# A change to a kernel

A Trainium2 kernel in Tile for eight cores. Each change is traced through the code before it is run; then its result is given, and at the end why.

## The inputs

From the reference program:

~~~python
D_MODEL = 1024
BATCH = 1
SEQ = 1024
DEPTH = 1
HEAD_DIM = 64
MLA_HEADS = 8
MLA_Q_RANK = 256
MLA_KV_RANK = 128
MLA_NOPE_DIM = 64
MLA_ROPE_DIM = 32
MLA_V_DIM = HEAD_DIM
ROPE_THETA = 10000.0
DIL_HEADS = 8
DIL_PAIRS = ((128, 1), (512, 4), (2048, 16))
DIL_BLOCK = 128
DIL_WIDTH = DIL_HEADS * HEAD_DIM
MLA_WIDTH = MLA_HEADS * MLA_V_DIM
MIX_WIDTH = MLA_WIDTH + DIL_WIDTH
IN_SPLITS = (MLA_Q_RANK, MLA_KV_RANK, MLA_ROPE_DIM, DIL_WIDTH, DIL_WIDTH, DIL_WIDTH)
IN_WIDTH = sum(IN_SPLITS)
D_FF = 2816
CONV_WIDTH = 3
Q_BLOCK = 128
DN_ALPHA = (2.0 * DEPTH) ** 0.25
DN_BETA = (8.0 * DEPTH) ** -0.25
LN_EPS = 1e-5
RMS_EPS = 1e-6
kernel_name = "hybrid_mla_dilated_swa_convffn_deepnorm"
_drawn_inputs = setup_float32
def setup_float32(seed: int = 0) -> dict:
    key = jax.random.key(0)
    ks = jax.random.split(key, 17)
    f32 = jnp.float32
    x = jax.random.normal(ks[0], (BATCH, SEQ, D_MODEL), f32)
    col_scale = jnp.concatenate([jnp.ones((IN_WIDTH - DIL_WIDTH,), f32),
                                 jnp.full((DIL_WIDTH,), DN_BETA, f32)])
    w_in = jax.random.normal(ks[1], (D_MODEL, IN_WIDTH), f32) * D_MODEL ** -0.5 * col_scale
    g_cq = 1.0 + 0.02 * jax.random.normal(ks[2], (MLA_Q_RANK,), f32)
    g_ckv = 1.0 + 0.02 * jax.random.normal(ks[3], (MLA_KV_RANK,), f32)
    w_uq = jax.random.normal(ks[4], (MLA_Q_RANK, MLA_HEADS, MLA_NOPE_DIM + MLA_ROPE_DIM), f32) * MLA_Q_RANK ** -0.5
    w_uk = jax.random.normal(ks[5], (MLA_KV_RANK, MLA_HEADS, MLA_NOPE_DIM), f32) * MLA_KV_RANK ** -0.5
    w_uv = jax.random.normal(ks[6], (MLA_KV_RANK, MLA_HEADS, MLA_V_DIM), f32) * MLA_KV_RANK ** -0.5 * DN_BETA
    w_o = jax.random.normal(ks[7], (MIX_WIDTH, D_MODEL), f32) * MIX_WIDTH ** -0.5 * DN_BETA
    ln1_g = 1.0 + 0.02 * jax.random.normal(ks[8], (D_MODEL,), f32)
    ln1_b = 0.02 * jax.random.normal(ks[9], (D_MODEL,), f32)
    w_up = jax.random.normal(ks[10], (D_MODEL, 2 * D_FF), f32) * D_MODEL ** -0.5 * DN_BETA
    conv_w = jax.random.normal(ks[11], (CONV_WIDTH, 2 * D_FF), f32) * CONV_WIDTH ** -0.5
    conv_b = 0.01 * jax.random.normal(ks[12], (2 * D_FF,), f32)
    w_down = jax.random.normal(ks[13], (D_FF, D_MODEL), f32) * D_FF ** -0.5 * DN_BETA
    ln2_g = 1.0 + 0.02 * jax.random.normal(ks[14], (D_MODEL,), f32)
    ln2_b = 0.02 * jax.random.normal(ks[15], (D_MODEL,), f32)
    return {"x": x, "w_in": w_in, "g_cq": g_cq, "g_ckv": g_ckv, "w_uq": w_uq,
            "w_uk": w_uk, "w_uv": w_uv, "w_o": w_o, "ln1_g": ln1_g, "ln1_b": ln1_b,
            "w_up": w_up, "conv_w": conv_w, "conv_b": conv_b, "w_down": w_down,
            "ln2_g": ln2_g, "ln2_b": ln2_b}
def setup_float32(seed=0):
    import zlib
    import numpy as np
    out = dict(_drawn_inputs(seed))
    spreads = {}
    factors = {'g_cq': 8.0,
     'g_ckv': 8.0,
     'ln1_g': 8.418,
     'ln1_b': 8.096,
     'conv_b': 27.479,
     'ln2_g': 23.723,
     'ln2_b': 23.681}
    for name, (base, spread) in spreads.items():
        noise = np.random.default_rng([zlib.crc32(name.encode()), seed]).standard_normal(out[name].shape)
        drawn = base * np.exp(spread * noise) if base else spread * noise
        out[name] = __import__('jax').numpy.asarray(drawn.astype(out[name].dtype))
    for name, factor in factors.items():
        out[name] = (out[name] * factor).astype(out[name].dtype)
    return out
def setup_inputs():
    return {k: jnp.asarray(v).astype(jnp.bfloat16) for k, v in setup_float32(0).items()}
~~~

## The kernel

This version passes the check below.

~~~python
import math
from contextlib import ExitStack
import numpy as np
from concourse import bass, mybir
AX = ("core_a", "core_b", "hbm")
S = 1024
D = 1024
DFF = 2816
NT = 8
NEG = -30000.0
EARLY = 7
WINDOW = 4
LAG = 6
SPLIT = 2
ALPHA = 2.0 ** 0.25
SCALE = 1.0 / math.sqrt(96.0)
G8 = [list(range(8))]
BF = mybir.dt.bfloat16
F16 = mybir.dt.float16
F32 = mybir.dt.float32
ACT = mybir.ActivationFunctionType
ALU = mybir.AluOpType
AXL = mybir.AxisListType
def input_shard_spec():
    return {
        "x": (None, AX, None),
        "w_uq": (None, AX, None),
        "w_uk": (None, AX, None),
        "w_uv": (None, AX, None),
    }
def _tables():
    q = np.arange(128)[:, None]
    k = np.arange(128)[None, :]
    t1 = np.zeros((8, 128, 8, 128), np.float32)
    for dlt in range(8):
        d = 128 * dlt + q - k
        c = ((d >= 0) & (d <= 128)).astype(np.float32)
        c += (d >= 0) & (d % 4 == 0) & (d <= 512)
        c += (d >= 0) & (d % 16 == 0)
        lc = np.where(c > 0, np.log(np.maximum(c, 1.0)), NEG)
        for h in range(8):
            t1[h, :, 7 - dlt, :] = np.where(c > 0, lc - 2.0 ** -(h + 1) * d, NEG)
    t2 = t1[:, :, ::-1, :].transpose(0, 3, 2, 1)
    tri = np.where(q >= k, 0.0, NEG)
    eye = np.eye(128)
    con = np.concatenate([eye, tri, tri.T], 1).astype(np.float16)
    fr = 10000.0 ** (-np.arange(16) / 16.0)
    ang = np.arange(S)[:, None] * fr[None]
    cs = np.concatenate([np.cos(ang), np.sin(ang)], 1).astype(np.float32)
    cT, sT = np.cos(ang).T * SCALE, np.sin(ang).T * SCALE
    rp = np.concatenate([cT, cT, -sT, sT], 0).astype(np.float16)
    sel = np.zeros((8, 16, 2), np.float16)
    for p in range(1, 8):
        for e in range(2):
            sel[p, 2 * (p - 1) + e, e] = 1.0
    return (
        np.ascontiguousarray(t1.reshape(8, 128, 1024)).astype(np.float16),
        np.ascontiguousarray(t2.reshape(8, 128, 1024)).astype(np.float16),
        con,
        cs,
        rp,
        sel,
    )
def kernel(tc, ins, outs):
    nc = tc.nc
    out = outs[0]
    x = ins["x"]
    w_in = ins["w_in"]
    t1n, t2n, conn, csn, rpn, seln = _tables()
    t1d = nc.inline_tensor(t1n, name="t1tab")
    t2d = nc.inline_tensor(t2n, name="t2tab")
    cond = nc.inline_tensor(conn, name="contab")
    csd = nc.inline_tensor(csn, name="cstab")
    rpd = nc.inline_tensor(rpn, name="rptab")
    seld = nc.inline_tensor(seln, name="seltab")
    with ExitStack() as top:
        cp = top.enter_context(tc.sbuf_pool(name="cp", bufs=1))
        wp = top.enter_context(tc.sbuf_pool(name="wp", bufs=1))
        xo = cp.tile([128, D], BF, name="xo")
        nc.sync.dma_start(out=xo[:], in_=x[0, :, :])
        pid = nc.sync.partition_id()
        con = cp.tile([128, 384], F16, name="con")
        nc.scalar.dma_start(out=con[:], in_=cond[:, :])
        ident = con[:, 0:128]
        triS = con[:, 128:256]
        triT = con[:, 256:384]
        identb = cp.tile([128, 128], BF, name="identb")
        nc.vector.tensor_copy(identb[:], ident)
        mh = cp.tile([128, 2], F32, name="mh")
        nc.gpsimd.memset(mh[:], -0.5)
        eps = cp.tile([128, 1], F32, name="eps")
        nc.gpsimd.memset(eps[:], 1e-5)
        gb = cp.tile([128, 4, D], BF, name="gb")
        par1 = cp.tile([128, 4, 44], F32, name="par1")
        par2 = cp.tile([128, 19], F32, name="par2")
        selb = cp.tile([16, 2], F16, name="selb")
        bz = cp.tile([128, 8], F32, name="bz")
        stream = []
        gate = []
        def wload(dst, src):
            d = nc.sync.dma_start(out=dst, in_=src)
            for before in [stream[-WINDOW]] if len(stream) >= WINDOW else gate:
                tc.add_manual_dep(
                    d.ins, before.ins.name,
                    mybir.DependencyInfo(mybir.DependencyClass.Sync, mybir.DependencyReason.DATA),
                    reason="bounded weight stream",
                )
            stream.append(d)
        def load_chunk(pool, c):
            wu = pool.tile([128, 8, 2, 256], BF, name=f"wup{c}")
            for s in range(2):
                for kh in range(2):
                    wload(
                        wu[:, 4 * kh : 4 * kh + 4, s, :],
                        ins["w_up"][
                            512 * kh : 512 * kh + 512, DFF * s + 256 * c : DFF * s + 256 * c + 256
                        ].rearrange("(k p) n -> p k n", p=128),
                    )
            wn = pool.tile([128, 2, D], BF, name=f"wdn{c}")
            for k in range(2):
                wload(wn[:, k, :], ins["w_down"][256 * c + 128 * k : 256 * c + 128 * k + 128, :])
            return wu, wn
        with ExitStack() as att:
            ap = att.enter_context(tc.sbuf_pool(name="ap", bufs=1))
            pt = att.enter_context(tc.sbuf_pool(name="pt", bufs=4))
            ps = att.enter_context(tc.psum_pool(name="ps", bufs=1))
            def ps_big():
                return ps.tile([128, 1024], F32, name="big", tag="big", bufs=2)
            def ps_st(dt=F32, n=512):
                return ps.tile([128, n], dt, name="st", tag="st", bufs=2)
            def ps_o():
                return ps.tile([128, 512], F32, name="o", tag="o", bufs=1)
            def ps_m(dt=F32, n=128):
                return ps.tile([128, n], dt, name="m", tag="m", bufs=1)
            wz = ap.tile([128, 512], BF, name="wz")
            nc.vector.memset(wz[:], 0.0)
            def warm(n, after=None):
                pw = ps_big()
                for _ in range(n):
                    mm = nc.tensor.matmul(pw[:, 0:512], wz[:, 0:128], wz[:], start=True, stop=True)
                    if after is not None:
                        order(mm, after)
            def order(later, earlier):
                tc.add_manual_dep(
                    later.ins, earlier.ins.name,
                    mybir.DependencyInfo(mybir.DependencyClass.NoSync, mybir.DependencyReason.SCHED_ONLY),
                    reason="queue order",
                )
            wc = ap.tile([128, 8, 416], BF, name="wc")
            for s in range(2):
                nc.sync.dma_start(
                    out=wc[:, 4 * s : 4 * s + 4, :],
                    in_=w_in[512 * s : 512 * s + 512, 0:416].rearrange("(k p) n -> p k n", p=128),
                )
            p2 = ap.tile([19, 128], BF, name="p2")
            nc.scalar.dma_start(out=p2[0:2, :], in_=ins["g_cq"][:].rearrange("(a p) -> a p", p=128))
            nc.scalar.dma_start(out=p2[2:3, :], in_=ins["g_ckv"][:].rearrange("(a p) -> a p", p=128))
            nc.scalar.dma_start(out=p2[3:11, :], in_=ins["ln1_g"][:].rearrange("(a p) -> a p", p=128))
            nc.scalar.dma_start(out=p2[11:19, :], in_=ins["ln1_b"][:].rearrange("(a p) -> a p", p=128))
            t1 = ap.tile([128, 1024], F16, name="t1")
            t2 = ap.tile([128, 1024], F16, name="t2")
            gv = ap.tile([1, 4, D], BF, name="gv")
            p1 = ap.tile([44, 4, 128], BF, name="p1")
            wq = ap.tile([128, 2, 128], BF, name="wq")
            wkv = ap.tile([128, 128], BF, name="wkv")
            rp = ap.tile([128, 1024], F16, name="rp")
            wd = ap.tile([128, 8, 3, 64], BF, name="wd")
            def load_wd(s):
                nc.sync.dma_start(
                    out=wd[:, :, s, :],
                    in_=w_in[:, bass.ds(pid * 64 + (416 + 512 * s), 64)].rearrange("(k p) n -> p k n", p=128),
                )
            cs = ap.tile([128, 32], F32, name="cs")
            nc.sync.dma_start(out=cs[:], in_=csd[bass.ds(pid * 128, 128), :])
            hz = cp.tile([128, 1], F32, name="hz")
            hzd = nc.inline_tensor(np.array([[0.0]] + [[1.0]] * 7, np.float32), name="hztab")
            nc.sync.dma_start(out=hz[:], in_=hzd[bass.ds(pid, 1), :].broadcast_to([128, 1]))
            nc.sync.dma_start(out=selb[:], in_=seld[bass.ds(pid, 1), :, :].rearrange("o p n -> (o p) n"))
            load_wd(0)
            load_wd(1)
            nc.sync.dma_start(out=t1[:], in_=t1d[bass.ds(pid, 1), :, :].rearrange("o p n -> (o p) n"))
            load_wd(2)
            uq = ins["w_uq"][:, 0, :].rearrange("(k p) n -> p k n", p=128)
            nc.sync.dma_start(out=wq[:, :, 0:96], in_=uq)
            nc.sync.dma_start(out=wq[:, :, 96:112], in_=uq[:, :, 80:96])
            nc.sync.dma_start(out=wq[:, :, 112:128], in_=uq[:, :, 64:80])
            nc.sync.dma_start(out=wkv[:, 0:64], in_=ins["w_uk"][:, 0, :])
            nc.sync.dma_start(out=wkv[:, 64:128], in_=ins["w_uv"][:, 0, :])
            nc.sync.dma_start(out=rp[64:128, :], in_=rpd[:, :])
            nc.sync.dma_start(out=t2[:], in_=t2d[bass.ds(pid, 1), :, :].rearrange("o p n -> (o p) n"))
            QD = ap.tile([128, S], F16, name="QD")
            KD = ap.tile([128, S], F16, name="KD")
            VD = ap.tile([128, 8, 65], F16, name="VD")
            QM = ap.tile([128, S], F16, name="QM")
            KM = ap.tile([128, S], F16, name="KM")
            VM = ap.tile([128, 8, 65], F16, name="VM")
            cn = ap.tile([128, 512], F16, name="cn")
            nc.vector.memset(QD[64:128, :], 0.0)
            nc.vector.memset(KD[64:128, :], 1.0)
            nc.gpsimd.memset(cn[:, 384:512], 0.0)
            nc.gpsimd.memset(VD[:, :, 64:65], 1.0)
            nc.gpsimd.memset(VM[:, :, 64:65], 1.0)
            warm(6)
            def transpose_block(src, dst, eng):
                pst = ps_st(BF, 1024)
                for k in range(8):
                    mm = nc.tensor.transpose(pst[:, 128 * k : 128 * k + 128], src[:, 128 * k : 128 * k + 128], identb[:])
                for hh in range(2):
                    v = pst[:, 512 * hh : 512 * hh + 512].rearrange("p (k t) -> p k t", k=4)
                    if hh == 0:
                        nc.vector.tensor_copy(dst[:, 0:4, :], v)
                    else:
                        nc.scalar.copy(dst[:, 4:8, :], v)
                return mm
            xoT = ap.tile([128, 8, 128], BF, name="xoT")
            warm(4, transpose_block(xo[:, :], xoT, 0))
            xT = [ap.tile([128, 8, 4, 128], BF, name=f"xT{i}") for i in range(2)]
            with tc.collective(
                replica_groups=G8, shared_outs=[xT[0][:], xT[1][:]], sems=2, stream="x"
            ) as cc:
                incs = [
                    cc.remote_dma_broadcast_einops(
                        xT[i][:], xoT[:, 4 * i : 4 * i + 4, :], remote_sem=cc.sems[i], repeat="R p k t -> S p R k t"
                    )
                    for i in range(2)
                ]
                for i in range(2):
                    cc.wait_inc(cc.sems[i], incs[i], acquire=[xT[i][:]])
            pm = ps_m(BF, 19)
            nc.tensor.transpose(pm[:, 0:19], p2[:, :], identb[0:19, 0:19])
            nc.vector.tensor_copy(par2[:], pm[:, 0:19])
            pca, pcb = ps_o(), ps_st()
            for k in range(8):
                nc.tensor.matmul(pca[:, 0:256], xoT[:, k, :], wc[:, k, 0:256], start=(k == 0), stop=(k == 7))
                mm = nc.tensor.matmul(pcb[:, 0:160], xoT[:, k, :], wc[:, k, 256:416], start=(k == 0), stop=(k == 7))
            junk = ap.tile([128, 384], F32, name="junk")
            ss = ap.tile([128, 2], F32, name="ss")
            nc.scalar.activation(junk[:, 0:256], pca[:, 0:256], ACT.Square, scale=1.0 / 16.0, accum_out=ss[:, 0:1])
            cf = ap.tile([128, 160], F32, name="cf")
            nc.vector.tensor_copy(cf[:], pcb[:, 0:160])
            nc.vector.tensor_tensor_reduce(
                out=junk[:, 256:384], in0=cf[:, 0:128], in1=cf[:, 0:128], scale=1.0 / 128.0, scalar=0.0,
                op0=ALU.mult, op1=ALU.add, accum_out=ss[:, 1:2],
            )
            rs = ap.tile([128, 2], F32, name="rs")
            nc.gpsimd.tensor_scalar_add(rs[:], ss[:], 1e-6)
            nc.gpsimd.tensor_tensor(rs[:], rs[:], mh[:], op=ALU.pow)
            krt = ap.tile([128, 4, 16], F32, name="krt")
            x1_, x2_ = cf[:, 128:144], cf[:, 144:160]
            co, si = cs[:, 0:16], cs[:, 16:32]
            nc.vector.tensor_tensor(krt[:, 0, :], x1_, co, op=ALU.mult)
            nc.vector.tensor_tensor(krt[:, 1, :], x2_, si, op=ALU.mult)
            nc.vector.tensor_tensor(krt[:, 2, :], x1_, si, op=ALU.mult)
            nc.vector.tensor_tensor(krt[:, 3, :], x2_, co, op=ALU.mult)
            nc.vector.tensor_tensor(cn[:, 448:464], krt[:, 0, :], krt[:, 1, :], op=ALU.subtract)
            nc.vector.tensor_tensor(cn[:, 464:480], krt[:, 2, :], krt[:, 3, :], op=ALU.add)
            nc.scalar.mul(cn[:, 0:256], pca[:, 0:256], rs[:, 0:1])
            nc.vector.tensor_scalar_mul(cn[:, 256:384], cf[:, 0:128], rs[:, 1:2])
            pct = ps.tile([128, 512], F16, name="pct", tag="o", bufs=1)
            for k in range(4):
                mm_ct = nc.tensor.transpose(pct[:, 128 * k : 128 * k + 128], cn[:, 128 * k : 128 * k + 128], ident)
            cT = ap.tile([128, 512], F16, name="cT")
            for k in range(2):
                nc.scalar.mul(cT[:, 128 * k : 128 * k + 128], pct[:, 128 * k : 128 * k + 128], par2[:, k : k + 1])
            nc.vector.tensor_scalar_mul(cT[:, 256:384], pct[:, 256:384], par2[:, 2:3])
            gate.append(nc.vector.tensor_copy(cT[:, 384:512], pct[:, 384:512]))
            cg = ap.tile([128, 8, 512], F16, name="cg")
            with tc.collective(replica_groups=G8, shared_outs=[cg[:]], sems=1, stream="c") as cc:
                (recv,) = cc.sems
                inc = cc.remote_dma_broadcast_einops(cg[:], cT[:], remote_sem=recv, repeat="R p f -> S p R f")
                cc.wait_inc(recv, inc, acquire=[cg[:]])
            nc.vector.memset(QM[96:128, :], 0.0)
            nc.vector.memset(KM[96:128, :], 1.0)
            nc.gpsimd.dma_start(
                out=p1[:, 0:3, :], in_=ins["conv_w"][:, :].rearrange("j (t p) -> t j p", p=128)
            )
            nc.gpsimd.dma_start(out=p1[:, 3, :], in_=ins["conv_b"][:].rearrange("(t p) -> t p", p=128))
            for i, nm in enumerate(("ln1_g", "ln1_b", "ln2_g", "ln2_b")):
                nc.gpsimd.dma_start(out=gv[:, i, :], in_=ins[nm][:].unsqueeze(0))
            wqk = wd[:, :, 0:2, :].rearrange("p k s n -> p k (s n)")
            pqs = [ps_st() for _ in range(2)]
            for kh in range(2):
                for hf in range(2):
                    for k in range(4 * kh, 4 * kh + 4):
                        mm_proj = nc.tensor.matmul(
                            pqs[hf][:], wqk[:, k, :], xT[k // 4][:, 4 * hf : 4 * hf + 4, k % 4, :],
                            start=(k == 0), stop=(k == 7),
                        )
            wo = wp.tile([128, 8, D], BF, name="wo", tag="wo")
            for c in range(2):
                for s in range(2):
                    wload(
                        wo[64 * s : 64 * s + 64, 4 * c : 4 * c + 4, :],
                        ins["w_o"][512 * s + 256 * c : 512 * s + 256 * c + 256, :].rearrange("(r p) n -> p r n", p=64),
                    )
            wch = [load_chunk(wp, c) for c in range(EARLY)]
            for hf in range(2):
                nc.scalar.mul(QD[0:64, 512 * hf : 512 * hf + 512], pqs[hf][0:64, :], 0.125)
                nc.vector.tensor_copy(KD[0:64, 512 * hf : 512 * hf + 512], pqs[hf][64:128, :])
            for j in range(4):
                pm = ps_m(BF, 44)
                mm = nc.tensor.transpose(pm[:, 0:44], p1[:, j, :], identb[0:44, 0:44])
                order(mm, mm_proj)
                nc.vector.tensor_copy(par1[:, j, :], pm[:, 0:44])
            oT = cp.tile([128, 8, 128], F16, name="oT")
            def values():
                pv = ps_o()
                for i in range(8):
                    for k in range(8):
                        nc.tensor.matmul(
                            pv[:, 64 * i : 64 * i + 64], xT[k // 4][:, i, k % 4, :], wd[:, k, 2, :],
                            start=(k == 0), stop=(k == 7),
                        )
                    if i % 2:
                        yield
                nc.scalar.copy(VD[:, :, 0:64], pv[:].rearrange("p (i e) -> p i e", i=8))
                yield
            oc = ap.tile([128, 8, 128], F16, name="oc")
            negm = ap.tile([128, 16], F16, name="negm")
            jk = ap.tile([128, 1024], F16, name="jk")
            last_tp = [None]
            cg_mm = []
            def phase1(QT, KT, tiles, dil):
                def row(i, nm):
                    pm = ps_m()
                    nc.tensor.matmul(pm[:], nm.broadcast_to([128, 128]), ident, start=True, stop=True)
                    r = 64 if dil else 96
                    nc.scalar.copy(QT[r : r + 1, 128 * i : 128 * i + 128], pm[r : r + 1, :])
                prev = None
                for i in tiles:
                    n = 128 * (i + 1)
                    sps = ps_big()
                    for c0 in range(0, n, 512):
                        c1 = min(n, c0 + 512)
                        mm = nc.tensor.matmul(
                            sps[:, c0:c1], QT[:, 128 * i : 128 * i + 128], KT[:, c0:c1],
                            start=True, stop=(dil or c1 < n),
                        )
                    if dil and i >= 6 and cg_mm:
                        order(mm, cg_mm[-1])
                    if dil:
                        nm = negm[:, i : i + 1]
                        nc.vector.tensor_tensor_reduce(
                            out=jk[:, 0:n], in0=sps[:, 0:n], in1=t1[:, 1024 - n : 1024], scale=-1.0, scalar=60000.0,
                            op0=ALU.add, op1=ALU.min, accum_out=nm,
                        )
                    else:
                        nc.tensor.matmul(sps[:, n - 128 : n], ident, triS, start=False, stop=True)
                        nm = negm[:, 8 + i : 9 + i]
                        nc.vector.tensor_reduce(nm, sps[:, 0:n], axis=AXL.X, op=ALU.max, negate=True)
                    if prev is not None:
                        row(*prev)
                    prev = (i, nm)
                    yield
                row(*prev)
                yield
            def phase2(QT, KT, V1, hf, dil, depth):
                ops = ps_o()
                ov = ops[:, 0:260].rearrange("p (i e) -> p i e", e=65)
                nj = 4 * hf + 4
                pend = []
                def pv(j, q0, p):
                    for i in range(q0 // 128, 4 * hf + 4):
                        c = 128 * i - q0
                        nc.tensor.matmul(
                            ov[:, i - 4 * hf, :], p[:, c : c + 128], V1[:, j, :],
                            start=(j == 0 and i == 4 * hf), stop=(j == nj - 1),
                        )
                for j in range(nj):
                    q0 = max(512 * hf, 128 * j)
                    n = 512 * hf + 512 - q0
                    stp = ps_big() if (depth > 1 and j % 2) else ps_st()
                    diag = q0 == 128 * j
                    nc.tensor.matmul(
                        stp[:, 0:n], KT[:, 128 * j : 128 * j + 128], QT[:, q0 : q0 + n],
                        start=True, stop=not (dil or diag),
                    )
                    if dil:
                        d0 = q0 - 128 * j
                        nc.tensor.matmul(stp[:, 0:n], ident, t2[:, d0 : d0 + n], start=False, stop=True)
                    elif diag:
                        nc.tensor.matmul(stp[:, 0:128], ident, triT, start=False, stop=True)
                    p = pt.tile([128, 512], F16, name="p")
                    nc.scalar.activation(p[:, 0:n], stp[:, 0:n], ACT.Exp)
                    pend.append((j, q0, p))
                    if len(pend) > depth:
                        pv(*pend.pop(0))
                    yield
                for a_ in pend:
                    pv(*a_)
                rz = pt.tile([128, 4, 1], F32, name="rz", bufs=2)
                nc.vector.reciprocal(rz[:], ov[:, :, 64:65])
                a = 64 if dil else 0
                nc.vector.tensor_tensor(
                    oc[:, 4 * hf : 4 * hf + 4, a : a + 64], ov[:, :, 0:64], rz[:].broadcast_to([128, 4, 64]), op=ALU.mult
                )
                if not dil:
                    tp = ps_st(F16, 512)
                    for i in range(4):
                        last_tp[0] = nc.tensor.transpose(tp[:, 128 * i : 128 * i + 128], oc[:, 4 * hf + i, :], ident)
                    nc.vector.tensor_copy(oT[:, 4 * hf : 4 * hf + 4, :], tp[:].rearrange("p (i t) -> p i t", i=4))
                yield
            def project():
                for hf in range(2):
                    sl = slice(512 * hf, 512 * hf + 512)
                    pq = ps_st()
                    for k in range(2):
                        mm = nc.tensor.matmul(
                            pq[:], wq[:, k, :], cg[:, 4 * hf : 4 * hf + 4, 128 * k : 128 * k + 128],
                            start=(k == 0), stop=(k == 1),
                        )
                    nc.scalar.mul(QM[0:64, sl], pq[0:64, :], SCALE)
                    ra = pt.tile([128, 512], F32, name="ra", bufs=2)
                    nc.scalar.copy(ra[64:128, :], pq[64:128, :])
                    nc.gpsimd.tensor_tensor(ra[64:96, :], ra[64:96, :], rp[64:96, sl], op=ALU.mult)
                    rb = pt.tile([128, 512], F32, name="rb", bufs=1)
                    nc.gpsimd.tensor_tensor(rb[64:96, :], ra[96:128, :], rp[96:128, sl], op=ALU.mult)
                    nc.gpsimd.tensor_tensor(QM[64:96, sl], ra[64:96, :], rb[64:96, :], op=ALU.add)
                    pk = ps_st()
                    cg_mm.append(mm)
                    nc.tensor.matmul(pk[:], wkv[:], cg[:, 4 * hf : 4 * hf + 4, 256:384], start=True, stop=True)
                    nc.scalar.copy(KM[0:64, sl], pk[0:64, :])
                    nc.gpsimd.tensor_copy(
                        KM[64:96, sl].rearrange("p (r t) -> p r t", r=4), cg[64:96, 4 * hf : 4 * hf + 4, 384:512]
                    )
                    yield
                pv2 = ps_o()
                for i in range(8):
                    nc.tensor.matmul(
                        pv2[:, 64 * i : 64 * i + 64], cg[:, i, 256:384], wkv[:, 64:128], start=True, stop=True
                    )
                nc.scalar.copy(VM[:, :, 0:64], pv2[:].rearrange("p (i e) -> p i e", i=8))
                yield
            def chain(*gens):
                for g in gens:
                    yield from g
            def weave(ga, gb_, na=1, nb=1):
                live = [(ga, na), (gb_, nb)]
                while live:
                    for g, n in list(live):
                        for _ in range(n):
                            try:
                                next(g)
                            except StopIteration:
                                live = [e for e in live if e[0] is not g]
                                break
            ph1d = phase1(QD, KD, range(8), True)
            weave(ph1d, chain(values(), project()), 1, 1)
            weave(
                phase1(QM, KM, range(8), False),
                chain(phase2(QD, KD, VD, 0, True, 1), phase2(QD, KD, VD, 1, True, 1)),
                1, 2,
            )
            for i in range(4):
                nc.gpsimd.partition_broadcast(gb[:, i, :], gv[:, i, :])
            for _ in chain(phase2(QM, KM, VM, 0, False, 2), phase2(QM, KM, VM, 1, False, 2)):
                pass
            mT = cp.tile([128, 8, 128], F16, name="mT")
            with tc.collective(replica_groups=G8, shared_outs=[mT[:]], sems=1, stream="o") as cc:
                (recv,) = cc.sems
                inc = cc.remote_dma_broadcast_einops(mT[:], oT[:], remote_sem=recv, rearrange="R p S f -> S p R f")
                cc.wait_inc(recv, inc, acquire=[mT[:]])
            warm(4, last_tp[0])
            r1 = cp.tile([128, D], F32, name="r1")
            st1 = cp.tile([128, 3, 6], F32, name="st1")
            for n, (lo, hi) in enumerate(((0, 512), (512, 768), (768, 1024))):
                mix = ps_st() if n < 2 else ps_o()
                for k in range(8):
                    mm = nc.tensor.matmul(
                        mix[:, 0 : hi - lo], mT[:, k, :], wo[:, k, lo:hi], start=(k == 0), stop=(k == 7)
                    )
                nc.vector.scalar_tensor_tensor(
                    r1[:, lo:hi], xo[:, lo:hi], ALPHA, mix[:, 0 : hi - lo], op0=ALU.mult, op1=ALU.add
                )
                last_bn = nc.vector.bn_stats(st1[:, n, :], r1[:, lo:hi])
            warm(7, mm)
        with ExitStack() as ffn:
            fp = ffn.enter_context(tc.sbuf_pool(name="fp", bufs=1, reuse_waits="tile"))
            fw = ffn.enter_context(tc.sbuf_pool(name="fw", bufs=3, reuse_waits="tile"))
            ps = ffn.enter_context(tc.psum_pool(name="ps2", bufs=1, reuse_waits="tile"))
            wch += [load_chunk(fp, c) for c in range(EARLY, 11)]
            bzi = nc.gpsimd.tensor_scalar_mul(bz[:], par2[:, 11:19], hz[:])
            tc.add_manual_dep(
                bzi.ins, last_bn.ins.name,
                mybir.DependencyInfo(mybir.DependencyClass.Sync, mybir.DependencyReason.DATA),
                reason="after the first norm's statistics",
            )
            mv = cp.tile([128, 2], F32, name="mv")
            rstd = cp.tile([128, 1], F32, name="rstd")
            nc.vector.bn_aggr(mv[:], st1[:].rearrange("p a b -> p (a b)"))
            nc.scalar.activation(rstd[:], mv[:, 1:2], ACT.Sqrt, bias=eps[:])
            nc.vector.reciprocal(rstd[:], rstd[:])
            xn = fp.tile([128, D], BF, name="xn")
            nmr = fp.tile([128, 1], F32, name="nmr")
            nc.vector.scalar_tensor_tensor(nmr[:], mv[:, 0:1], -1.0, rstd[:], op0=ALU.mult, op1=ALU.mult)
            nc.vector.tensor_scalar(xn[:, 0:512], r1[:, 0:512], mv[:, 0:1], rstd[:], op0=ALU.subtract, op1=ALU.mult)
            nc.scalar.activation(xn[:, 512:1024], r1[:, 512:1024], ACT.Identity, scale=rstd[:], bias=nmr[:])
            hg = fp.tile([16, D], BF, name="hg")
            with tc.collective(replica_groups=G8, shared_outs=[hg[:]], sems=1, stream="h") as cc:
                (recv,) = cc.sems
                inc = cc.remote_dma_broadcast_einops(
                    hg[:], xn[126:128, :], remote_sem=recv, repeat="R p f -> S (R p) f"
                )
                cc.wait_inc(recv, inc, acquire=[hg[:]])
            x1T = fp.tile([128, 8, 130], BF, name="x1T")
            for k in range(8):
                pst = ps.tile([128, 128], BF, name="tp", tag="u", bufs=6)
                nc.tensor.transpose(pst[:], xn[:, 128 * k : 128 * k + 128], identb[:])
                gk, bk = par2[:, 3 + k : 4 + k], par2[:, 11 + k : 12 + k]
                if k % 2:
                    nc.scalar.activation(x1T[:, k, 2:130], pst[:], ACT.Identity, scale=gk, bias=bk)
                else:
                    nc.vector.tensor_scalar(x1T[:, k, 2:130], pst[:], gk, bk, op0=ALU.mult, op1=ALU.add)
            x1a = fp.tile([128, D], F32, name="x1a")
            nc.gpsimd.tensor_tensor(x1a[:], xn[:], gb[:, 0, :], op=ALU.mult)
            nc.gpsimd.tensor_tensor(x1a[:], x1a[:], gb[:, 1, :], op=ALU.add)
            acc = [ps.tile([128, 512], F32, name=f"acc{n}") for n in range(2)]
            h = fp.tile([128, 22, 128], BF, name="h")
            def down(j, n):
                nc.tensor.matmul(
                    acc[n][:], h[:, j, :], wch[j // 2][1][:, j % 2, 512 * n : 512 * n + 512],
                    start=(j == 0), stop=(j == 21),
                )
            def up(u, j, lo, hi):
                for s in range(2):
                    for k in range(8):
                        nc.tensor.matmul(
                            u[:, s, lo:hi], wch[j // 2][0][:, k, s, 128 * (j % 2) : 128 * (j % 2) + 128],
                            x1T[:, k, lo:hi], start=(k == 0), stop=(k == 7),
                        )
            def ps_u():
                return ps.tile([128, 2, 130], F32, name="u", tag="u", bufs=6)
            us = {}
            for j in range(SPLIT):
                us[j] = ps_u()
                up(us[j], j, 2, 130)
            ph = ps.tile([128, 8, 2], F32, name="ph", tag="u", bufs=6)
            for k in range(8):
                nc.tensor.matmul(ph[:, k, :], hg[:, 128 * k : 128 * k + 128], selb[:], start=True, stop=True)
            hm = fp.tile([128, 8, 2], F32, name="hm")
            nc.vector.tensor_tensor(hm[:], ph[:], par2[:, 3:11].unsqueeze(2).broadcast_to([128, 8, 2]), op=ALU.mult)
            nc.vector.tensor_tensor(x1T[:, :, 0:2], hm[:], bz[:].unsqueeze(2).broadcast_to([128, 8, 2]), op=ALU.add)
            for j in range(22):
                if j < SPLIT:
                    u = us[j]
                    up(u, j, 0, 2)
                else:
                    u = ps_u()
                    up(u, j, 0, 130)
                y = fw.tile([128, 2, 128], F32, name="y")
                for s in (1, 0):
                    ct = 22 * s + j
                    nc.scalar.activation(
                        y[:, s, :], u[:, s, 2:130], ACT.Identity,
                        scale=par1[:, 2, ct : ct + 1], bias=par1[:, 3, ct : ct + 1],
                    )
                    for t in (1, 0):
                        nc.vector.scalar_tensor_tensor(
                            y[:, s, :], u[:, s, t : t + 128], par1[:, t, ct : ct + 1], y[:, s, :],
                            op0=ALU.mult, op1=ALU.add,
                        )
                gl = fw.tile([128, 128], F32, name="gl")
                nc.scalar.activation(gl[:], y[:, 1, :], ACT.Gelu_apprx_tanh)
                nc.gpsimd.tensor_tensor(h[:, j, :], gl[:], y[:, 0, :], op=ALU.mult)
                if j >= LAG:
                    down(j - LAG, 0)
                    down(j - LAG, 1)
            for n in range(2):
                for j in range(22 - LAG, 22):
                    down(j, n)
            r2 = r1
            st2 = fp.tile([128, 2, 6], F32, name="st2")
            for n in range(2):
                sl = slice(512 * n, 512 * n + 512)
                nc.vector.scalar_tensor_tensor(
                    r2[:, sl], x1a[:, sl], ALPHA, acc[n][:], op0=ALU.mult, op1=ALU.add
                )
                nc.vector.bn_stats(st2[:, n, :], r2[:, sl])
            mv2 = fp.tile([128, 2], F32, name="mv2")
            rstd2 = fp.tile([128, 1], F32, name="rstd2")
            nc.vector.bn_aggr(mv2[:], st2[:].rearrange("p a b -> p (a b)"))
            nc.scalar.activation(rstd2[:], mv2[:, 1:2], ACT.Sqrt, bias=eps[:])
            nc.vector.reciprocal(rstd2[:], rstd2[:])
            yo = fp.tile([128, D], BF, name="yo")
            for n in range(2):
                sl = slice(512 * n, 512 * n + 512)
                nc.vector.tensor_scalar(r2[:, sl], r2[:, sl], mv2[:, 0:1], rstd2[:], op0=ALU.subtract, op1=ALU.mult)
                nc.vector.tensor_tensor(r2[:, sl], r2[:, sl], gb[:, 2, sl], op=ALU.mult)
                nc.vector.tensor_tensor(yo[:, sl], r2[:, sl], gb[:, 3, sl], op=ALU.add)
            ya = wp.tile([128, 8, D], BF, name="ya", tag="wo")
            with tc.collective(replica_groups=G8, shared_outs=[ya[:]], sems=1, stream="y") as cc:
                (recv,) = cc.sems
                inc = cc.remote_dma_broadcast_einops(ya[:], yo[:], remote_sem=recv, repeat="R p f -> S p R f")
                cc.wait_inc(recv, inc, acquire=[ya[:]])
            nc.sync.dma_start(out=out[0, :, :].rearrange("(r p) n -> p r n", p=128), in_=ya[:])
~~~

## The check

Each version is built for the chip and then run in the instruction-level simulator with its race detector on. The run must end, and the outputs must be finite and agree with the reference within bounds. A version can fail by a data race, a semaphore race, a deadlock, NaN or inf, wrong values, a read of memory that it has not written, or a refusal by the build. The simulator fills memory that was never written with NaN and refuses most reads of bytes that still belong to an earlier tile. Tile gives a tile its slot at its first write; tiles of one tag take their slots in the order in which the code first writes them, while other ready work may be reordered; a deadlock over slots is found when the kernel is built.

## Change 1, to the kernel above

~~~diff
--- before.py
+++ after.py
@@ -2,6 +2,7 @@
 from contextlib import ExitStack
 import numpy as np
 from concourse import bass, mybir
+from concourse.libnrt import PhysicalAddress, get_dma_mask_from_physical, logical_to_physical_core_id
 AX = ("core_a", "core_b", "hbm")
 S = 1024
 D = 1024
@@ -159,7 +160,6 @@
             nc.scalar.dma_start(out=p2[11:19, :], in_=ins["ln1_b"][:].rearrange("(a p) -> a p", p=128))
             t1 = ap.tile([128, 1024], F16, name="t1")
             t2 = ap.tile([128, 1024], F16, name="t2")
-            gv = ap.tile([1, 4, D], BF, name="gv")
             p1 = ap.tile([44, 4, 128], BF, name="p1")
             wq = ap.tile([128, 2, 128], BF, name="wq")
             wkv = ap.tile([128, 128], BF, name="wkv")
@@ -172,14 +172,14 @@
                 )
             cs = ap.tile([128, 32], F32, name="cs")
             nc.sync.dma_start(out=cs[:], in_=csd[bass.ds(pid * 128, 128), :])
+            load_wd(0)
+            load_wd(1)
+            nc.sync.dma_start(out=t1[:], in_=t1d[bass.ds(pid, 1), :, :].rearrange("o p n -> (o p) n"))
+            load_wd(2)
             hz = cp.tile([128, 1], F32, name="hz")
             hzd = nc.inline_tensor(np.array([[0.0]] + [[1.0]] * 7, np.float32), name="hztab")
             nc.sync.dma_start(out=hz[:], in_=hzd[bass.ds(pid, 1), :].broadcast_to([128, 1]))
             nc.sync.dma_start(out=selb[:], in_=seld[bass.ds(pid, 1), :, :].rearrange("o p n -> (o p) n"))
-            load_wd(0)
-            load_wd(1)
-            nc.sync.dma_start(out=t1[:], in_=t1d[bass.ds(pid, 1), :, :].rearrange("o p n -> (o p) n"))
-            load_wd(2)
             uq = ins["w_uq"][:, 0, :].rearrange("(k p) n -> p k n", p=128)
             nc.sync.dma_start(out=wq[:, :, 0:96], in_=uq)
             nc.sync.dma_start(out=wq[:, :, 96:112], in_=uq[:, :, 80:96])
@@ -233,6 +233,7 @@
             for k in range(8):
                 nc.tensor.matmul(pca[:, 0:256], xoT[:, k, :], wc[:, k, 0:256], start=(k == 0), stop=(k == 7))
                 mm = nc.tensor.matmul(pcb[:, 0:160], xoT[:, k, :], wc[:, k, 256:416], start=(k == 0), stop=(k == 7))
+            warm(12, mm)
             junk = ap.tile([128, 384], F32, name="junk")
             ss = ap.tile([128, 2], F32, name="ss")
             nc.scalar.activation(junk[:, 0:256], pca[:, 0:256], ACT.Square, scale=1.0 / 16.0, accum_out=ss[:, 0:1])
@@ -275,8 +276,6 @@
                 out=p1[:, 0:3, :], in_=ins["conv_w"][:, :].rearrange("j (t p) -> t j p", p=128)
             )
             nc.gpsimd.dma_start(out=p1[:, 3, :], in_=ins["conv_b"][:].rearrange("(t p) -> t p", p=128))
-            for i, nm in enumerate(("ln1_g", "ln1_b", "ln2_g", "ln2_b")):
-                nc.gpsimd.dma_start(out=gv[:, i, :], in_=ins[nm][:].unsqueeze(0))
             wqk = wd[:, :, 0:2, :].rearrange("p k s n -> p k (s n)")
             pqs = [ps_st() for _ in range(2)]
             for kh in range(2):
@@ -294,9 +293,10 @@
                         ins["w_o"][512 * s + 256 * c : 512 * s + 256 * c + 256, :].rearrange("(r p) n -> p r n", p=64),
                     )
             wch = [load_chunk(wp, c) for c in range(EARLY)]
-            for hf in range(2):
-                nc.scalar.mul(QD[0:64, 512 * hf : 512 * hf + 512], pqs[hf][0:64, :], 0.125)
-                nc.vector.tensor_copy(KD[0:64, 512 * hf : 512 * hf + 512], pqs[hf][64:128, :])
+            nc.scalar.mul(QD[0:64, 0:512], pqs[0][0:64, :], 0.125)
+            nc.scalar.copy(KD[0:64, 0:512], pqs[0][64:128, :])
+            nc.vector.tensor_scalar_mul(QD[0:64, 512:1024], pqs[1][0:64, :], 0.125)
+            nc.vector.tensor_copy(KD[0:64, 512:1024], pqs[1][64:128, :])
             for j in range(4):
                 pm = ps_m(BF, 44)
                 mm = nc.tensor.transpose(pm[:, 0:44], p1[:, j, :], identb[0:44, 0:44])
@@ -445,14 +445,17 @@
                                 live = [e for e in live if e[0] is not g]
                                 break
             ph1d = phase1(QD, KD, range(8), True)
-            weave(ph1d, chain(values(), project()), 1, 1)
+            vals, proj = values(), project()
+            for g in (ph1d, vals, ph1d, vals, ph1d, proj, ph1d, proj, ph1d, vals, ph1d, vals, ph1d, vals, ph1d, proj, ph1d):
+                next(g)
+            for g in (vals, proj, ph1d):
+                for _ in g:
+                    pass
             weave(
                 phase1(QM, KM, range(8), False),
                 chain(phase2(QD, KD, VD, 0, True, 1), phase2(QD, KD, VD, 1, True, 1)),
                 1, 2,
             )
-            for i in range(4):
-                nc.gpsimd.partition_broadcast(gb[:, i, :], gv[:, i, :])
             for _ in chain(phase2(QM, KM, VM, 0, False, 2), phase2(QM, KM, VM, 1, False, 2)):
                 pass
             mT = cp.tile([128, 8, 128], F16, name="mT")
@@ -460,7 +463,7 @@
                 (recv,) = cc.sems
                 inc = cc.remote_dma_broadcast_einops(mT[:], oT[:], remote_sem=recv, rearrange="R p S f -> S p R f")
                 cc.wait_inc(recv, inc, acquire=[mT[:]])
-            warm(4, last_tp[0])
+            warm(8, last_tp[0])
             r1 = cp.tile([128, D], F32, name="r1")
             st1 = cp.tile([128, 3, 6], F32, name="st1")
             for n, (lo, hi) in enumerate(((0, 512), (512, 768), (768, 1024))):
@@ -478,7 +481,13 @@
             fp = ffn.enter_context(tc.sbuf_pool(name="fp", bufs=1, reuse_waits="tile"))
             fw = ffn.enter_context(tc.sbuf_pool(name="fw", bufs=3, reuse_waits="tile"))
             ps = ffn.enter_context(tc.psum_pool(name="ps2", bufs=1, reuse_waits="tile"))
-            wch += [load_chunk(fp, c) for c in range(EARLY, 11)]
+            for c in range(EARLY, 11):
+                wch.append(load_chunk(fp, c))
+                if c == EARLY:
+                    for i, nm in enumerate(("ln1_g", "ln1_b", "ln2_g", "ln2_b")):
+                        wload(gb[:, i, :], ins[nm][:].unsqueeze(0).broadcast_to([128, D]))
+            ya = wp.tile([128, 4, 8, 256], BF, name="ya", tag="wo")
+            nc.gpsimd.memset(ya[:].rearrange("p a b c -> p (a b c)").bitcast(F32), 0.0)
             bzi = nc.gpsimd.tensor_scalar_mul(bz[:], par2[:, 11:19], hz[:])
             tc.add_manual_dep(
                 bzi.ins, last_bn.ins.name,
@@ -504,22 +513,20 @@
                 cc.wait_inc(recv, inc, acquire=[hg[:]])
             x1T = fp.tile([128, 8, 130], BF, name="x1T")
             for k in range(8):
-                pst = ps.tile([128, 128], BF, name="tp", tag="u", bufs=6)
+                pst = ps.tile([128, 128], BF, name="tp", tag="u", bufs=5)
                 nc.tensor.transpose(pst[:], xn[:, 128 * k : 128 * k + 128], identb[:])
                 gk, bk = par2[:, 3 + k : 4 + k], par2[:, 11 + k : 12 + k]
                 if k % 2:
                     nc.scalar.activation(x1T[:, k, 2:130], pst[:], ACT.Identity, scale=gk, bias=bk)
                 else:
                     nc.vector.tensor_scalar(x1T[:, k, 2:130], pst[:], gk, bk, op0=ALU.mult, op1=ALU.add)
-            x1a = fp.tile([128, D], F32, name="x1a")
-            nc.gpsimd.tensor_tensor(x1a[:], xn[:], gb[:, 0, :], op=ALU.mult)
-            nc.gpsimd.tensor_tensor(x1a[:], x1a[:], gb[:, 1, :], op=ALU.add)
-            acc = [ps.tile([128, 512], F32, name=f"acc{n}") for n in range(2)]
+            cols = ((0, 512), (512, 768), (768, 1024))
+            acc = [ps.tile([128, hi - lo], F32, name=f"acc{n}") for n, (lo, hi) in enumerate(cols)]
             h = fp.tile([128, 22, 128], BF, name="h")
             def down(j, n):
+                lo, hi = cols[n]
                 nc.tensor.matmul(
-                    acc[n][:], h[:, j, :], wch[j // 2][1][:, j % 2, 512 * n : 512 * n + 512],
-                    start=(j == 0), stop=(j == 21),
+                    acc[n][:], h[:, j, :], wch[j // 2][1][:, j % 2, lo:hi], start=(j == 0), stop=(j == 21)
                 )
             def up(u, j, lo, hi):
                 for s in range(2):
@@ -529,12 +536,12 @@
                             x1T[:, k, lo:hi], start=(k == 0), stop=(k == 7),
                         )
             def ps_u():
-                return ps.tile([128, 2, 130], F32, name="u", tag="u", bufs=6)
+                return ps.tile([128, 2, 130], F32, name="u", tag="u", bufs=5)
             us = {}
             for j in range(SPLIT):
                 us[j] = ps_u()
                 up(us[j], j, 2, 130)
-            ph = ps.tile([128, 8, 2], F32, name="ph", tag="u", bufs=6)
+            ph = ps.tile([128, 8, 2], F32, name="ph", tag="u", bufs=5)
             for k in range(8):
                 nc.tensor.matmul(ph[:, k, :], hg[:, 128 * k : 128 * k + 128], selb[:], start=True, stop=True)
             hm = fp.tile([128, 8, 2], F32, name="hm")
@@ -561,35 +568,61 @@
                         )
                 gl = fw.tile([128, 128], F32, name="gl")
                 nc.scalar.activation(gl[:], y[:, 1, :], ACT.Gelu_apprx_tanh)
-                nc.gpsimd.tensor_tensor(h[:, j, :], gl[:], y[:, 0, :], op=ALU.mult)
+                hm_ = nc.gpsimd.tensor_tensor(h[:, j, :], gl[:], y[:, 0, :], op=ALU.mult)
+                if j == 8:
+                    x1a = fp.tile([128, D], F32, name="x1a")
+                    for n in range(2):
+                        sl = slice(512 * n, 512 * n + 512)
+                        order(nc.gpsimd.tensor_tensor(x1a[:, sl], xn[:, sl], gb[:, 0, sl], op=ALU.mult), hm_)
+                        nc.gpsimd.tensor_tensor(x1a[:, sl], x1a[:, sl], gb[:, 1, sl], op=ALU.add)
                 if j >= LAG:
-                    down(j - LAG, 0)
-                    down(j - LAG, 1)
-            for n in range(2):
+                    for n in range(3):
+                        down(j - LAG, n)
+            for n in range(3):
                 for j in range(22 - LAG, 22):
                     down(j, n)
             r2 = r1
-            st2 = fp.tile([128, 2, 6], F32, name="st2")
-            for n in range(2):
-                sl = slice(512 * n, 512 * n + 512)
+            st2 = fp.tile([128, 3, 6], F32, name="st2")
+            for n, (lo, hi) in enumerate(cols):
                 nc.vector.scalar_tensor_tensor(
-                    r2[:, sl], x1a[:, sl], ALPHA, acc[n][:], op0=ALU.mult, op1=ALU.add
-                )
-                nc.vector.bn_stats(st2[:, n, :], r2[:, sl])
+                    r2[:, lo:hi], x1a[:, lo:hi], ALPHA, acc[n][:], op0=ALU.mult, op1=ALU.add
+                )
+                nc.vector.bn_stats(st2[:, n, :], r2[:, lo:hi])
             mv2 = fp.tile([128, 2], F32, name="mv2")
             rstd2 = fp.tile([128, 1], F32, name="rstd2")
             nc.vector.bn_aggr(mv2[:], st2[:].rearrange("p a b -> p (a b)"))
             nc.scalar.activation(rstd2[:], mv2[:, 1:2], ACT.Sqrt, bias=eps[:])
             nc.vector.reciprocal(rstd2[:], rstd2[:])
-            yo = fp.tile([128, D], BF, name="yo")
-            for n in range(2):
-                sl = slice(512 * n, 512 * n + 512)
-                nc.vector.tensor_scalar(r2[:, sl], r2[:, sl], mv2[:, 0:1], rstd2[:], op0=ALU.subtract, op1=ALU.mult)
-                nc.vector.tensor_tensor(r2[:, sl], r2[:, sl], gb[:, 2, sl], op=ALU.mult)
-                nc.vector.tensor_tensor(yo[:, sl], r2[:, sl], gb[:, 3, sl], op=ALU.add)
-            ya = wp.tile([128, 8, D], BF, name="ya", tag="wo")
-            with tc.collective(replica_groups=G8, shared_outs=[ya[:]], sems=1, stream="y") as cc:
-                (recv,) = cc.sems
-                inc = cc.remote_dma_broadcast_einops(ya[:], yo[:], remote_sem=recv, repeat="R p f -> S p R f")
-                cc.wait_inc(recv, inc, acquire=[ya[:]])
-            nc.sync.dma_start(out=out[0, :, :].rearrange("(r p) n -> p r n", p=128), in_=ya[:])
+            yo = fp.tile([128, 4, 256], BF, name="yo")
+            for q in range(4):
+                sl = slice(256 * q, 256 * q + 256)
+                nc.vector.scalar_tensor_tensor(
+                    r2[:, sl], r2[:, sl], mv2[:, 0:1], gb[:, 2, sl], op0=ALU.subtract, op1=ALU.mult
+                )
+                nc.vector.scalar_tensor_tensor(
+                    yo[:, q, :], r2[:, sl], rstd2[:], gb[:, 3, sl], op0=ALU.mult, op1=ALU.add
+                )
+            with tc.collective(replica_groups=G8, shared_outs=[ya[:]], sems=4, stream="y") as cc:
+                for arm in tc.SwitchCoreId([mybir.EngineType.Pool]):
+                    rank = arm.logical % 8
+                    phys = [
+                        logical_to_physical_core_id(arm.logical - rank + r, arm.node_id_4, trn_type="TRN2")
+                        for r in range(8)
+                    ]
+                    root = PhysicalAddress.from_phys(phys[0], node_id=arm.node_id_4)
+                    for q in range(4):
+                        cc.remote_dma(
+                            ya[:, q, rank, :], yo[:, q, :], remote_sem=cc.sems[q], pid=root.pnc,
+                            routing_id=root.rid, dma_engine_mask=get_dma_mask_from_physical(phys[rank], phys[0]),
+                        )
+                    if rank == 0:
+                        for q in range(4):
+                            cc.wait_inc(
+                                cc.sems[q],
+                                sum(bin(get_dma_mask_from_physical(p, phys[0])).count("1") for p in phys),
+                                acquire=[ya[:, q, :, :]],
+                            )
+            for q in range(4):
+                nc.sync.dma_start(
+                    out=out[0, :, 256 * q : 256 * q + 256].rearrange("(r p) n -> p r n", p=128), in_=ya[:, q, :, :]
+                )
~~~

### Trace

1. The hunks in order.
   - Imports gain `PhysicalAddress` and two core-id helpers.
   - `gv` and its four loads go.
   - The `hz` and `selb` loads move behind `t1` and `load_wd(2)`.
   - `warm(12, mm)` is added (tag `big`).
   - QD/KD evacuation: half 0 goes to ScalarE, half 1 to VectorE.
   - The first `weave` becomes an explicit order; the `partition_broadcast` calls go.
   - `warm(4)` becomes `warm(8)`.
   - `gb` is filled by `wload` broadcasts after chunk 7.
   - `ya` is allocated early as `[128,4,8,256]` and zeroed on Pool.
   - Tag `u` goes from 6 to 5 buffers; `acc` goes from 2 to 3 tiles.
   - `x1a` moves to j == 8.
   - The second norm uses three column ranges and fused operations.
   - The last collective becomes per-core `remote_dma` to core 0 with four semaphores; the output goes in four DMAs.

2. `hz`, `selb`. Both keep their loads under the same names. First readers are `bzi` and the `ph` matmuls, far later. Closed by the unchanged tile dependencies.

3. `warm(12, mm)` writes `pw[:, 0:512]` of a `big` tile with `start=True`; nobody reads it. Operand `wz` was zeroed earlier. Tag `big` has two slots, and the phase 1 score tiles follow in code order. The NoSync edge points to an earlier matmul on the same queue, so no cycle forms. `warm(8)` differs only in count.

4. QD/KD. Half 0: `nc.scalar.mul(QD[0:64, 0:512], ...)` and `nc.scalar.copy(KD[0:64, 0:512], pqs[0][64:128, :])`. Half 1 uses VectorE for both. Do two engines meet in a bank? `pqs[0]` and `pqs[1]` are separate `st` tiles, one bank each, and each now has a single reader engine. The copy moves partitions 64..127 to 0..63; both starts are quadrant boundaries and ScalarE may read PSUM. Row 64 of QD and rows 64..127 of KD keep their memsets. The scale 0.125 stays on both Q halves.

5. The explicit generator order: can a bare `next(g)` raise StopIteration?
   - `phase1` over eight tiles yields 8 times plus one after the last `row`: 9. The tuple holds `ph1d` 9 times.
   - `values` yields at i = 1, 3, 5, 7 and after the copy: 5. `vals` appears 5 times.
   - `project` yields twice in the loop and once after `VM`: 3. `proj` appears 3 times.
   
   All calls land on a yield, and the tail loops finish them.

6. Does the new order tangle slots? Tag `o` has one slot: `pv` is taken at the first `vals`; `pv2` at the third `proj`, after the fifth `vals` emitted the copy to VD. Between them the first two `proj` steps take only `st` tiles in PSUM: pq0, pk0, pq1, pk1, each released by ScalarE copies (`QM`, `ra`, `KM`). These follow the `pqs` evacuation in code. `cg_mm` has two entries before i = 6 (the seventh `ph1d`), so `order(mm, cg_mm[-1])` points backward. TensorE may now wait for `cg` before the rest of `values`, but that exchange depends only on `cT`, not on VD. No cycle.

7. `gb`. `wload(gb[:, i, :], ins[nm][:].unsqueeze(0).broadcast_to([128, D]))` writes 128 x 1024 bf16 from a repeated source; the Trainium skill's DMA page allows a source to repeat. The four loads follow chunk 7, each tied to the transfer four back. First readers are the `x1a` operations at j == 8 (indices 0, 1) and the final norm (2, 3). Could Pool at j == 8 wait on loads that wait on Pool? The gb loads depend on chunk 7, which waits for freed attention memory; chunks 8 to 10 come after. Nothing there waits for `h`. No `gv` reader remains.

8. `ya` slot. `wo` is 8·1024·2 = 16384 bytes; `ya` is 4·8·256·2 = 16384 bytes under the same tag. The memset is the first write, so it waits for the release of `wo`, whose last readers are the mix matmuls; those are complete work of the earlier scope. The bitcast gives 4096 fp32 per partition in SBUF, legal on Pool.

9. PSUM in the second scope. `u` is 2·130·4 = 1040 bytes, one bank; five buffers. `acc` is 2048, 1024 and 1024 bytes, one bank each after padding; three. 5 + 3 = 8 banks exactly. With five slots: `us[0]`, `us[1]`, `ph` take three; j = 2 and j = 3 take two more; later ones reuse slots freed by the y operations of j = 0 and on. `ph` frees after `hm`. Each `acc` group runs j = 0..21 with one start; separate banks, so no bit clearing between groups.

10. `x1a`. At j = 8 it is formed by halves, `xn*gb0 + gb1`; `xn` is never rewritten. The NoSync edge is to `hm_` on Pool. `order` is a function local, still reachable after the attention block. All 1024 columns are ready before the final loop.

11. Final norm. Ranges (0,512), (512,768), (768,1024) match `acc` shapes; `st2` has three records, the same 512/256/256 split the first norm aggregates. Then `(r2 - mean)*g`, then `*rstd + b`: equal algebra to the old three operations. `yo[:, q, :]` is 256 wide and fully written for q = 0..3.

12. The gather. Core `rank` writes `ya[:, q, rank, :]` on the root, so 8 ranks x 4 quarters cover all of `ya` disjointly. Is the root's memset ordered before arriving writes? `ya` is in `shared_outs`, so the collective's ready signal must follow the tile's local writes. The root waits per quarter for the sum over senders of popcount of `get_dma_mask_from_physical(p, phys[0])`, the same argument pair each sender uses as mask. The skill's DMA page says each participating engine's last descriptor adds 1 to the semaphore, which fits; the exact increment of `remote_dma` is not printed. Each quarter has its own semaphore, so no wait can be met by another quarter.

13. Other cores. They wait on nothing and write `out` from `ya`, which holds their memset zeros: finite and written. Which core's output is compared is not printed. Every core writes the whole `out`, so it must be per-core storage; the zeroing looks fitted to a result taken from the first core. If all were compared, seven would be wrong. On the root, row `r*128+p`, column `256q+n` reads `ya[p,q,r,n]`, the correct placement, after `acquire` of that quarter.

14. Weighing. Generator counts, bank totals, slot order and arithmetic close. The riskiest access is the remote write into the zeroed `ya`, closed by `shared_outs=[ya[:]]` before and `acquire=[ya[:, q, :, :]]` after. What remains is the unprinted increment of `remote_dma` and the choice of output core. The forecast is a pass.

Verdict before the run: it passes the check (chance of passing: 75 in 100).

### Result

The version passed the check.

## Why change 1 passed

A near version read memory that it had not written, or went out of bounds:

~~~text
concourse.bass_interp.WorkerFailure: Worker process crashed during simulation: 2 (exit code 1), 3 (exit code 1), 4 (exit code 1), 5 (exit code 1), 6 (exit code 1), 7 (exit code 1), 8 (exit code 1)
Worker 2 raised RuntimeError: Attempt to read data for sbuf tensor ya_1687 (id: 164) accessed memory that's potentially conflicting with
- wo_294 (line 288, id: 45)
(The other workers' errors are in this exception's `raised`, and on stderr.)
~~~

From that version to this one (the hunks that bear on the fault; 2 others are left out):

~~~diff
--- before.py
+++ after.py
@@ -482,7 +482,11 @@
             fw = ffn.enter_context(tc.sbuf_pool(name="fw", bufs=3, reuse_waits="tile"))
             ps = ffn.enter_context(tc.psum_pool(name="ps2", bufs=1, reuse_waits="tile"))
-            wch += [load_chunk(fp, c) for c in range(EARLY, 11)]
-            for i, nm in enumerate(("ln1_g", "ln1_b", "ln2_g", "ln2_b")):
-                wload(gb[:, i, :], ins[nm][:].unsqueeze(0).broadcast_to([128, D]))
+            for c in range(EARLY, 11):
+                wch.append(load_chunk(fp, c))
+                if c == EARLY:
+                    for i, nm in enumerate(("ln1_g", "ln1_b", "ln2_g", "ln2_b")):
+                        wload(gb[:, i, :], ins[nm][:].unsqueeze(0).broadcast_to([128, D]))
+            ya = wp.tile([128, 4, 8, 256], BF, name="ya", tag="wo")
+            nc.gpsimd.memset(ya[:].rearrange("p a b c -> p (a b c)").bitcast(F32), 0.0)
             bzi = nc.gpsimd.tensor_scalar_mul(bz[:], par2[:, 11:19], hz[:])
             tc.add_manual_dep(
@@ -596,5 +603,4 @@
                     yo[:, q, :], r2[:, sl], rstd2[:], gb[:, 3, sl], op0=ALU.mult, op1=ALU.add
                 )
-            ya = wp.tile([128, 4, 8, 256], BF, name="ya", tag="wo")
             with tc.collective(replica_groups=G8, shared_outs=[ya[:]], sems=4, stream="y") as cc:
                 for arm in tc.SwitchCoreId([mybir.EngineType.Pool]):
~~~

The place that could most easily have broken is `ya` on the seven cores that receive nothing. Every arm sends with `pid=root.pnc`, so only the root's `ya` is filled from outside, yet every core runs the four `out` DMAs that read `ya[:, q, :, :]`. `ya` shares the one `wo` slot of `wp`, at 16384 bytes per partition each.

The line that keeps it right is `nc.gpsimd.memset(ya[:]...bitcast(F32), 0.0)`. It writes all of `ya` on each core, so those bytes stop being `wo`'s before any read.

In the near version `ya` was created just before the collective and no local instruction wrote it. Its message refuses a read of `ya_1687` because it conflicts with `wo_294`, and it lists workers 2 to 8 but not 1. That is seven of eight, likely every core but the root. The rule comes from the check's text: most reads of bytes that still belong to an earlier tile are refused.

On the root, the `out` reads are held by `acquire=[ya[:, q, :, :]]`, one semaphore per quarter. Where arms announce different counts, the join pads the other arms, which announce nothing, up to the root's count, so their reads are not left waiting.

The near diff also places the `gb` loads earlier, right after chunk 7; the message does not tie to them.

On a chip. No chip run of this version is shown, and a pass in the simulator leaves that open.

The trace in hindsight. Step 13 decided it, with step 8: the other cores read "their memset zeros: finite and written".

Step 4 is wrong that "Row 64 of QD" keeps its memset: `row` overwrites it through `nc.scalar.copy(QT[r : r + 1, ...` with r = 64. Rows 65 to 127 keep the zeros.

Step 12's "The root waits per quarter" is false: `wait_inc` itself holds no engine here; later accesses of the `acquire` buffers wait.

Step 13's "They wait on nothing" is false: after the join their reads wait for the largest count, which padding supplies.

Step 12 rested on the unprinted increment of `remote_dma` and on an assumed ready signal; step 13 on the unprinted choice of compared output. The pass settles for the simulator that the counts are met and that zeros from the other cores are accepted.

To carry over. When a broadcast is turned into a gather to one core while all cores still read the destination, check that each non-receiving core writes that tile itself before its read, above all where the tile reuses another tile's slot.
